# A change to a kernel

A Trainium2 kernel in raw Bass. Each change is traced through the code before it is run; then its result is given, and at the end why.

## The inputs

From the reference program:

~~~python
D_MODEL = 1024
BATCH = 1
SEQ = 2048
DEPTH = 1
DEC_BATCH = 1
DEC_SEQ = 32
PAST_LEN = 512
CHUNK = 64
PAST_CHUNKS = 8
ATT_WINDOW = PAST_CHUNKS * CHUNK
BAND = ATT_WINDOW + CHUNK
MIX_W = D_MODEL
ATT_W = MIX_W // 2
CONV_W = MIX_W - ATT_W
HEAD_DIM = 64
N_HEADS = ATT_W // HEAD_DIM
REL_CLIP = 128
N_REL = 2 * REL_CLIP + 1
CONV_WIDTH = 31
CONV_HIST = CONV_WIDTH - 1
D_FF = -(-8 * D_MODEL // (3 * 256)) * 256
PLE_DIM = 256
IN_COLS = 3 * ATT_W + 2 * CONV_W
EPS = 1e-6
NEG = -1e30
kernel_name = 'hybrid_chunk_attn_conformer_conv_step'
_drawn_inputs = setup_inputs
def setup_inputs(seed: int = 0) -> dict:
    key = jax.random.key(seed)
    ks = jax.random.split(key, 23)
    rows = min(ATT_WINDOW, PAST_LEN)
    def nrm(k, shape, scale):
        return jax.random.normal(k, shape, jnp.float32) * scale
    return {
        'x_prompt': nrm(ks[0], (BATCH, SEQ, D_MODEL), 1.0),
        'x_sample': nrm(ks[1], (DEC_BATCH, DEC_SEQ, D_MODEL), 1.0),
        'p_prompt': nrm(ks[2], (DEPTH, BATCH, SEQ, PLE_DIM), 1.0),
        'p_sample': nrm(ks[3], (DEPTH, DEC_BATCH, DEC_SEQ, PLE_DIM), 1.0),
        'cache_k': nrm(ks[4], (DEPTH, DEC_BATCH, rows, N_HEADS, HEAD_DIM), 1.0),
        'cache_v': nrm(ks[5], (DEPTH, DEC_BATCH, rows, N_HEADS, HEAD_DIM), 0.5),
        'state_conv': nrm(ks[6], (DEPTH, DEC_BATCH, CONV_HIST, CONV_W), 0.5),
        'g_mix': 1.0 + nrm(ks[7], (DEPTH, D_MODEL), 0.02),
        'w_in': nrm(ks[8], (DEPTH, D_MODEL, IN_COLS), D_MODEL ** -0.5),
        'q_gain': 1.0 + nrm(ks[9], (DEPTH, HEAD_DIM), 0.02),
        'k_gain': 1.0 + nrm(ks[10], (DEPTH, HEAD_DIM), 0.02),
        'rel_bias': nrm(ks[11], (DEPTH, N_HEADS, N_REL), 0.1),
        'conv_w': nrm(ks[12], (DEPTH, CONV_WIDTH, CONV_W), CONV_WIDTH ** -0.5),
        'conv_b': nrm(ks[13], (DEPTH, CONV_W), 0.01),
        'conv_ln_g': 1.0 + nrm(ks[14], (DEPTH, CONV_W), 0.02),
        'conv_ln_b': nrm(ks[15], (DEPTH, CONV_W), 0.01),
        'w_out': nrm(ks[16], (DEPTH, MIX_W, D_MODEL), MIX_W ** -0.5),
        'g_ffn': 1.0 + nrm(ks[17], (DEPTH, D_MODEL), 0.02),
        'w_gate_up': nrm(ks[18], (DEPTH, D_MODEL, 2 * D_FF), D_MODEL ** -0.5),
        'w_down': nrm(ks[19], (DEPTH, D_FF, D_MODEL), D_FF ** -0.5),
        'g_ple': 1.0 + nrm(ks[20], (DEPTH, D_MODEL), 0.02),
        'w_ple_gate': nrm(ks[21], (DEPTH, D_MODEL, D_MODEL), D_MODEL ** -0.5),
        'w_ple_proj': nrm(ks[22], (DEPTH, PLE_DIM, D_MODEL), PLE_DIM ** -0.5),
    }
def setup_inputs(seed=0):
    import zlib
    import numpy as np
    out = dict(_drawn_inputs(seed))
    spreads = {}
    factors = {'q_gain': 31.469,
     'rel_bias': 8.0,
     'conv_b': 7.398,
     'conv_ln_g': 6.148,
     'conv_ln_b': 25.997,
     'g_ffn': 4.444,
     'g_ple': 64.0}
    for name, (base, spread) in spreads.items():
        noise = np.random.default_rng([zlib.crc32(name.encode()), seed]).standard_normal(out[name].shape)
        drawn = base * np.exp(spread * noise) if base else spread * noise
        out[name] = __import__('jax').numpy.asarray(drawn.astype(out[name].dtype))
    for name, factor in factors.items():
        out[name] = (out[name] * factor).astype(out[name].dtype)
    return out
~~~

## The kernel

This version passes the check below. Parts that the changes do not touch are left out, as marked.

~~~python
from contextlib import ExitStack
import concourse.bass as bass
from concourse import mybir
F32 = mybir.dt.float32
F32R = mybir.dt.float32r
ACT = mybir.ActivationFunctionType
ALU = mybir.AluOpType
AX = mybir.AxisListType
P = 128
D = 1024
SEQ, DEC = 2048, 32
NT = SEQ + DEC
NB = 5
N = NT // NB
KD = D // P
AW = 512
CT = AW // P
HEADS, HD = 8, 64
CHUNK, PAST = 64, 512
TAPS, HIST = 31, 30
FF = 2816
KF = FF // P
PLE = 256
KP = PLE // P
EPS = 1e-6
NEG = -1e30
TG = 104
NG = N // TG
V_GMIX, V_GFFN, V_GPLE, V_GQ, V_GK, V_CB, V_LG, V_LB, V_CW = 0, 8, 16, 24, 25, 26, 30, 34, 38
NVEC = V_CW + CT * TAPS
GPAD = HIST + SEQ + HIST + DEC
BW = 5 * P
EXT = 767
ORDER = (1, 2, 3, 4, 0)
QKV = 12
def build(nc, t):
    with ExitStack() as ctx:
        def sb(name, shape, dt=F32, until=None):
            return (until or ctx).enter_context(nc.sbuf_tensor(name, shape, dt))
        def dram(name, shape, dt):
            return nc.dram_tensor(name, shape, dt, kind="Internal").ap()
        c = {
            "vec": sb("vec", [P, NVEC]), "ones": sb("ones", [P, P]), "ident": sb("ident", [P, P]),
            "eps": sb("eps", [P, 1]), "gq8": sb("gq8", [P, 1]),
            "y": sb("y", [P, CT, N]),
        }
        s = {
            "qh2": dram("qh2_d", (HEADS * P, NT), F32), "ql2": dram("ql2_d", (HEADS * P, NT), F32),
            "k2": dram("k2_d", (HEADS * P, NT), F32),
            "ck2": dram("ck2_d", (HEADS * P, PAST), F32), "cv2": dram("cv2_d", (PAST, HEADS * P), F32),
            "v2": dram("v2_d", (NT, HEADS * P), F32),
            "uh": dram("uh_d", ((NB - 1) * P, KD * N), F32), "ul": dram("ul_d", ((NB - 1) * P, KD * N), F32),
            "mh": dram("mh_d", (AW, NT), F32), "ml": dram("ml_d", (AW, NT), F32),
            "w_glu": dram("w_glu_lo", (8 * P, D), F32), "w_out": dram("w_out_lo", (D, D), F32), "w_gu": dram("w_gu_lo", (2 * FF, D), F32),
            "w_down": dram("w_down_lo", (D, FF), F32), "w_ple": dram("w_ple_lo", (D, D + PLE), F32),
        }
        c["x_in"] = [ctx.enter_context(nc.semaphore(f"x_in{k}")) for k in range(KD)]
        c["uh"], c["ul"] = (sb(n, [P, KD, N], F32R) for n in ("uh", "ul"))
        c["wres"] = sb("wres", [P, 2 * QKV, KD * P], F32R)
        c["x"], c["z8"] = (sb(n, [P, KD, N]) for n in ("x", "z8"))
        for n in ("mix_in", "first_in", "second_in", "first_split", "hi_done", "lo_done", "used", "cv_mm", "cv_xc",
                  "cv_sq", "cv_sd"):
            c[n] = ctx.enter_context(nc.semaphore(n))
        for n, k in (("w_in", 3), ("low_dma", 4), ("mix_out", 2), ("st_g", 2), ("st_qk", 2)):
            c[n] = [ctx.enter_context(nc.semaphore(f"{n}{q}")) for q in range(k)]
        c["psum"] = ctx.enter_context(nc.psum_tensor("psum", [P, 8, 512], F32))
        places(c)
        with ExitStack() as middle:
            c["rstd"] = sb("rstd", [P, NB, N], until=middle)
            for n in ("q_in0", "q_in1", "q_in2", "q_in3", *(f"kv_in{g}" for g in range(8)), "first_g", "bias_in0"):
                c[n] = middle.enter_context(nc.semaphore(n))
            each = (QKV // 3 + 3) * 16
            c["block"] = ctx.enter_context(nc.Block())
            project(nc, t, c, s)
            attend(nc, t, c, s, {"w_in": each, "hi_done": QKV + 8, "lo_done": QKV + 8, "used": NB * QKV + 6})
        GLUS = 8 * (NB - 1)
        finish(nc, t, c, s, {"w_in": each + 16 * GLUS // 2, "hi_done": QKV + 8 + GLUS, "lo_done": QKV + 16,
                             "used": NB * QKV + 8 + GLUS, "low_dma": [16 * GLUS // 2] * 2 + [0] * 2})
def places(c):
    w = c["wres"]
    def at(first, slots, pattern, **sizes):
        return w[:, first:first + slots, :].rearrange("p s e -> p (s e)").rearrange(pattern, **sizes)
    c["pth"] = at(4, 3, "p (a t q) -> p a t q", a=2, t=6)
    ends = at(7, 1, "p (x a q) -> p x a q", x=2, a=2)
    c["ath"], c["atl"] = ends[:, 0, :, :], ends[:, 1, :, :]
    c["k2"] = at(8, 4, "p (h n) -> p h n", h=2)
    c["v2"] = at(12, 4, "p (t h d) -> p t h d", h=2, d=P)
    c["qh2"] = at(16, 2, "p (s h q) -> p s h q", s=4, h=2)
    c["ql2"] = at(18, 2, "p (s h q) -> p s h q", s=4, h=2)
    c["ptl"] = at(20, 3, "p (a t q) -> p a t q", a=2, t=6)
    c["kc"] = at(23, 1, "p (h n) -> p h n", h=2)
    flat, x = w[:, :, :].rearrange("p s e -> p (s e)"), c["x"][:, :, :].rearrange("p k n -> p (k n)")
    half = KF // 2
    def tiles(v, first, count, width):
        return v[:, first:first + count * width].rearrange("p (k n) -> p k n", n=width)
    c["bias0"] = x[:, 2 * KD * P:2 * KD * P + 2 * BW].rearrange("p (h n) -> p h n", h=2)
    c["first_sd"] = x[:, KF * P:KF * P + N]
    c["f_raw"] = [tiles(x, first, half, P) for first in (0, half * P)]
    c["f_hi"] = [tiles(flat, first, half, P) for first in (16384, 19840)]
    c["f_lo"] = [tiles(flat, first, half, P) for first in (18432, 14848, 21248, 22656)]
    c["mh"], c["ml"] = (tiles(flat, first, KD, N) for first in (8192, 11520))
    hl = [*(half * N + f * N for f in range(8)), 17792, 24064]
    c["hh"] = lambda f: flat[:, f * N:(f + 1) * N]
    c["hl"] = lambda f: flat[:, hl[f]:hl[f] + N] if f < len(hl) else c["hl_last"][:, :]
def pair_rows(d, hp, c0, width):
    return d[hp * 2 * P:(hp + 1) * 2 * P, c0:c0 + width].rearrange("(hh p) n -> p hh n", hh=2)
def load_queries(sp, c, s, n):
    hp, g = divmod(n, 9)
    wd = DEC if g == 8 else 2 * P
    for dst, src in ((c["qh2"], s["qh2"]), (c["ql2"], s["ql2"])):
        sp.dma_start(dst[:, n % 4, :, 0:wd].bitcast(F32), pair_rows(src, hp, g * 2 * P, wd)).then_inc(c[f"q_in{n % 4}"], 16)
def biases(sp, t, hp, dst, arrived):
    ext = t["ext"]
    sp.dma_start(dst, bass.AP(ext.tensor, P - 1 + 2 * hp * P * EXT, [[EXT - 1, P], [P * EXT, 2], [1, BW]])).then_inc(arrived, 16)
def mix_load(sp, c, s, b):
    for dst, src in ((c["mh"], "mh"), (c["ml"], "ml")):
        sp.dma_start(dst[:, 0:CT, :].bitcast(F32),
                     s[src].rearrange("(k p) n -> p k n", p=P)[:, :, b * N:(b + 1) * N]).then_inc(c["mix_in"], 16)
def unit_rows(of, u):
    kind, half = u["kind"], KF // 2 * P
    if kind in "XY":
        cols = slice((kind == "Y") * CT * P, ((kind == "Y") + 1) * CT * P)
        return of["w_out"][2 * u["pair"] * P:2 * (u["pair"] + 1) * P, cols].rearrange("(m p) c -> p m c", p=P)
    if kind == "O":
        return of["w_out"][u["m"] * P:(u["m"] + 1) * P, :]
    if kind in "GU":
        r = 2 * (u["half"] * (KF // 2) + u["f"]) + (kind == "U")
        return of["w_gu"][r * P:(r + 1) * P, :]
    if kind == "D":
        return of["w_down"][u["m"] * P:(u["m"] + 1) * P, u["half"] * half:(u["half"] + 1) * half]
    return of["w_ple"][u["m"] * P:(u["m"] + 1) * P, :]
def unit_tiles(place, u, kts):
    if u["kind"] in "XY":
        return place[:, 0:kts, :].rearrange("p (m k) c -> p m (k c)", m=2)
    return place[:, 0:kts, :].rearrange("p k c -> p (k c)")
def load_chunk(sp, c, s, hp, g):
    c0, cols = g * 2 * P, slice(hp * 2 * P, (hp + 1) * 2 * P)
    sp.dma_start(c["k2"][:, :, c0:c0 + 2 * P].bitcast(F32), pair_rows(s["k2"], hp, c0, 2 * P)).then_inc(c[f"kv_in{g}"], 16)
    sp.dma_start(c["v2"][:, 2 * g:2 * g + 2, :, :].rearrange("p t h d -> p t (h d)").bitcast(F32),
                 s["v2"][c0:c0 + 2 * P, cols].rearrange("(t p) d -> p t d", p=P)).then_inc(c[f"kv_in{g}"], 16)
def passes(nc, out, w, u, kts, first, last):
    mm = None
    for n, (kw, ku) in enumerate(kts):
        for j, (wp, up) in enumerate(((0, 0), (0, 1), (1, 0))):
            mm = nc.tensor.matmul(out, w[wp](kw), u[up](ku), start=first and n == 0 and j == 0,
                                  stop=last and n == len(kts) - 1 and j == 2)
    return mm
def twins(d, m, x):
    return d[m * 2 * P:(m + 1) * 2 * P, :].rearrange("(p x) n -> x p n", x=2)[x]
def project(nc, t, c, s):
    QK, V0, NU, NC, NG0 = 8, 8, QKV, 16, 6
    PW = PAST // 2
    with ExitStack() as ctx:
        def sb(name, shape, dt=F32):
            return ctx.enter_context(nc.sbuf_tensor("a_" + name, shape, dt))
        def sem(name):
            return ctx.enter_context(nc.semaphore("a_" + name))
        vec, uh, ul, rstd = c["vec"], c["uh"], c["ul"], c["rstd"]
        pairs = c["wres"][:, :, :].rearrange("p (i x) (k c) -> p i x k c", x=2, c=P)
        w_hi, w_lo = pairs[:, :, 0, :, :], pairs[:, :, 1, :, :]
        room = sb("room", [P, 2, KD * P])
        later = rstd[:, 2:, :].rearrange("p b n -> p (b n)")[:, 0:KD * P]
        w_raw = [e.rearrange("p (k c) -> p k c", c=P) for e in (room[:, 0, :], room[:, 1, :], later)]
        znx = room[:, :, 0:2 * N].rearrange("p s (x n) -> p s x n", x=2).bitcast(F32R)
        x, zqk = c["x"], c["z8"]
        g_raw = x[:, :, :].rearrange("p k n -> p (k n)")[:, 0:3 * KD * P].rearrange("p (s e) -> p s e", s=3)
        first_sq = [zqk[:, 0, :], zqk[:, 1, :], zqk[:, 2, :], zqk[:, 3, :]] + [c["y"][:, e, :] for e in range(CT)]
        ssum = sb("ssum", [P, N])
        zn, zsq = c["y"][:, 0:2, :], c["y"][:, 2, :]
        zsh, zsl = sb("zsh", [P, 2, N], F32R), sb("zsl", [P, N], F32R)
        xsq = [c["y"][:, 3, :], sb("xsq", [P, N])[:, :]]
        r48, r48x = sb("r48", [48, N]), sb("r48x", [P, N], F32R)
        sel, selT = sb("sel", [P, 8, 48], F32R), sb("selT", [P, 8, P], F32R)
        early = zqk[:, 4:8, :].rearrange("p k n -> p (k n)")
        sel_f = early[:, 0:3 * P].rearrange("p (u r) -> p u r", r=48)
        selT_z = early[:, 3 * P:3 * P + 8 * P].rearrange("r (u p) -> r u p", p=P)
        selT_f = selT_z[0:16]
        z = sb("z", [P, 2, N])
        vt = sb("vt", [TG, NG, P])
        v2 = sb("v2", [TG, 2, NG, 4, HD], F32R)
        cr, cc = sb("cr", [P, PW]), sb("cc", [P, 2 * PW], F32R)
        zero = sb("zero", [P, CT, HIST])
        psum = c["psum"]
        ps_rs, ps_ss = psum[:, 0, :], psum[:, 1, :]
        ps_bc, ps_vt, acc = psum[:, 2:4, :], psum[:, 4:6, :], psum[:, 6:8, :]
        vec_in, made, filled, shaped, sel_in = (sem(n) for n in ("vec_in", "made", "filled", "shaped", "sel_in"))
        w_in, w_first, hi_first = c["w_in"], sem("w_first"), sem("hi_first")
        FIRST, REST = slice(0, 2 * P), slice(2 * P, KD * P)
        tanh_out, glu_out = sem("tanh_out"), sem("glu_out")
        sq_first = [sem("sq_first0"), sem("sq_first1")]
        hi_done, lo_done, used, u_read = c["hi_done"], c["lo_done"], c["used"], sem("u_read")
        x_first = c["x_in"]
        x_in, x_hi, x_lo, x_sq, x_add = sem("x_in"), sem("x_hi"), sem("x_lo"), sem("x_sq"), sem("x_add")
        rs_mm, rs_sd, rs = sem("rs_mm"), sem("rs_sd"), sem("rs")
        z_out, z_sq, zs_hi, zs_lo = sem("z_out"), sem("z_sq"), sem("zs_hi"), sem("zs_lo")
        ss_mm, ss_sd, ss_r, r_hi, r_lo = sem("ss_mm"), sem("ss_sd"), sem("ss_r"), sem("r_hi"), sem("r_lo")
        bc_mm, zn_out, znh_out, znl_out = sem("bc_mm"), sem("zn_out"), sem("znh_out"), sem("znl_out")
        v_tr, v_out, vh_out, vl_out = sem("v_tr"), sem("v_out"), sem("vh_out"), sem("vl_out")
        st_qk = c["st_qk"]
        st_u = sem("st_u")
        st_v, st_vt = [sem("st_v0"), sem("st_v1")], sem("st_vt")
        cr_in, cr_hi, cr_lo, st_cr = sem("cr_in"), sem("cr_hi"), sem("cr_lo"), sem("st_cr")
        passed = sem("passed")
        def kept(bi):
            return ORDER[bi] >= 3
        def qk_stored(bi, j):
            each = [64 if j % 2 == 0 else 32 if kept(e) else 16 for e in range(NB)]
            return CT * sum(each[:bi]) + (j // 2 + 1) * each[bi] if bi >= 0 else 0
        def vt_stored(bi, m):
            return 16 * (CT * sum(kept(e) for e in range(bi)) + m)
        def piece_at(bi, i):
            return 4 * (bi - 1) + (i - 2) // 2 if bi and i in (2, 4, 6, 8) else None
        units = [(bi, i) for bi in range(NB) for i in range(NU if bi < NB - 1 else NU + NG0)]
        def after(bi, i):
            return (bi, i - NU) if i >= NU else (bi - 1, i)
        def zn_at(bi, i):
            e, d = after(bi, i)
            tiles = [[0, 1], [2], [3, 4], [5], [6], [7]] if e == NB - 1 else [[j] for j in range(QK)]
            return [(e, j) for j in tiles[d]] if e >= 0 and d < len(tiles) else []
        def v_at(bi, i):
            if 10 <= i < NU:
                return (bi, i - 10)
            e, d = after(bi, i)
            return (e, d + 2) if d < 2 and e >= 0 else None
        def squares_at(bi, i):
            if bi + 1 == NB:
                return ()
            if bi == 0:
                return (0, 1, 2) if i == 3 else (i - 1,) if 4 <= i <= 8 else ()
            return ((0, 1, 2), (3, 4), (5, 6), (7,))[i - 3] if 3 <= i <= 6 else ()
        def summed_at(bi):
            return 9 if bi == 0 else 8
        def bank(bi, i):
            return ps_bc[:, i, 0:N] if bi == 0 and i < 2 else acc[:, i % 2, 0:N]
        def stored_at(bi, i):
            if bi + 1 == NB:
                return ()
            if bi == 0:
                return (2 * i - 14, 2 * i - 13) if 7 <= i <= 10 else ()
            return (i - 2,) if 2 <= i <= 9 else ()
        def place(i):
            return i if i < NU else (i - NU + 2) % 4
        block = c["block"]
        @block.sync
        def _(sp):
            def weights(i):
                if i >= 3:
                    sp.wait_ge(lo_done, i - 2)
                sp.dma_start(w_raw[i % 3].rearrange("p k c -> p (k c)"),
                             t["w_in"][i * P:(i + 1) * P, :]).then_inc(w_in[i % 3], 16)
            def store_qk(bi, j):
                b, m, q = ORDER[bi], j // 2, j % 2
                cols = slice(b * N, (b + 1) * N)
                sp.wait_ge(znl_out, bi * QK + j + 1)
                if q == 0:
                    for part, d in enumerate((s["qh2"], s["ql2"])):
                        for x_ in range(2):
                            sp.dma_start(twins(d, m, x_)[:, cols], znx[:, 0, part, :].bitcast(F32)).then_inc(st_qk[0], 16)
                else:
                    sp.dma_start(s["k2"][m * 2 * P:(m + 1) * 2 * P, cols].rearrange("(p x) n -> p x n", x=2),
                                 znx[:, 1, :, :].bitcast(F32)).then_inc(st_qk[1], 16)
                    if kept(bi):
                        sp.dma_start(t["o_k"][m * P:(m + 1) * P, cols], zn[:, 1, :]).then_inc(st_qk[1], 16)
            def store_v(bi, m):
                rows = slice(ORDER[bi] * N, (ORDER[bi] + 1) * N)
                sp.wait_ge(vl_out, bi * CT + m + 1)
                sp.dma_start(s["v2"][rows, m * 2 * P:(m + 1) * 2 * P].rearrange("(g p) d -> p g d", p=TG),
                             v2[:, m % 2, :, :, :].rearrange("p g x d -> p g (x d)").bitcast(F32)).then_inc(st_v[m % 2], 16)
                if kept(bi):
                    sp.wait_ge(v_out, vt_stored(bi, m) // 16 + 1)
                    sp.dma_start(t["o_v"][rows, m * P:(m + 1) * P].rearrange("(g p) d -> p g d", p=TG),
                                 vt[:, :, :]).then_inc(st_vt, 16)
            def store_u(bi, k):
                rows = slice((ORDER[bi] - 1) * P, ORDER[bi] * P)
                for d, u in ((s["uh"], uh), (s["ul"], ul)):
                    sp.dma_start(d[rows, k * N:(k + 1) * N], u[:, k, :].bitcast(F32)).then_inc(st_u, 16)
            def piece_in(e):
                if e:
# ... lines 279 to 295 left out
            def glu_store(m):
                sp.wait_ge(glu_out, m + 1)
                sp.dma_start(t["o_g"][m * P:(m + 1) * P, HIST:HIST + N], zqk[:, 2 * m, :]).then_inc(c["first_g"], 16)
# ... lines 299 to 308 left out
            for bi, i in units:
# ... lines 310 to 351 left out
                if i == NU + 4:
                    sp.wait_ge(lo_done, NU + 7)
                    sp.dma_start(g_raw[:, 0, :], t["w_in"][QKV * P:(QKV + 1) * P, :]).then_inc(w_in[0], 16)
                if i == NU + 3:
                    sp.wait_ge(lo_done, NU + 6)
                    biases(sp, t, 0, c["bias0"], c["bias_in0"])
# ... lines 358 to 368 left out
        def _(act):
# ... lines 370 to 377 left out
            def tanh(m):
                act.wait_ge(z_out, NB * NU + 2 * m + 2)
# ... lines 380 to 397 left out
            def square_z(bi, j):
                act.wait_ge(z_out, bi * NU + j + 1)
                if bi or j >= 2:
                    act.wait_ge(ss_mm, bi * QK + max(j - 1, 0))
                if bi or j:
                    act.wait_ge(zs_lo, bi * QK + j)
                nc.scalar.activation(zsq, zqk[:, j, :], ACT.Square).then_inc(z_sq, 1)
                act.wait_ge(z_sq, bi * QK + j + 1)
                nc.scalar.activation(zsh[:, j % 2, :], zsq, ACT.Copy).then_inc(zs_hi, 1)
# ... lines 407 to 489 left out
        def _(pool):
# ... lines 491 to 524 left out
            for bi in range(NB):
                for j in range(QK):
# ... lines 527 to 531 left out
                    pool.wait_ge(zs_hi, bi * QK + j + 1)
                    pool.wait_ge(ss_mm, bi * QK + j)
                    nc.gpsimd.tensor_tensor(zsl[:, :], zsq, zsh[:, j % 2, :].bitcast(F32),
                                            ALU.subtract).then_inc(zs_lo, 1)
# ... lines 536 to 545 left out
        def _(dve):
# ... lines 547 to 550 left out
            def z_low(j):
                dve.wait_ge(zs_hi, j + 1)
                if j:
                    dve.wait_ge(ss_mm, j)
                nc.vector.tensor_tensor(zsl[:, :], zsq, zsh[:, j % 2, :].bitcast(F32), ALU.subtract).then_inc(zs_lo, 1)
# ... lines 556 to 589 left out
            def evict(bi, i):
# ... lines 591 to 600 left out
                if i >= NU and i % 2 == 0:
                    nc.vector.scalar_tensor_tensor(dst, bank(bi, i), 0.5, rstd[:, bi, :], ALU.mult,
                                                   ALU.mult).then_inc(z_out, 1)
                    return
                nc.vector.tensor_tensor(dst, bank(bi, i), rstd[:, bi, :], ALU.mult).then_inc(z_out, 1)
# ... lines 606 to 652 left out
        def _(pe):
# ... lines 654 to 658 left out
            def sum_z(bi, j):
# ... lines 660 to 663 left out
                pe.wait_ge(zs_lo, bi * QK + j + 1)
# ... lines 665 to 672 left out
            def transposes(bi, m):
                pe.wait_ge(z_out, bi * NU + V0 + m + 1)
# ... lines 675 to 685 left out
            def unit(bi, i):
# ... lines 687 to 690 left out
                if bi or i >= 4:
                    pe.wait_ge(z_out, bi * NU + i - 1)
# ... lines 693 to 751 left out
def attend(nc, t, c, s, base):
# ... lines 753 to 758 left out
    with ExitStack() as ctx:
        def sb(name, shape, dt=F32):
            return ctx.enter_context(nc.sbuf_tensor("b_" + name, shape, dt))
        def sem(name):
            return ctx.enter_context(nc.semaphore("b_" + name))
# ... lines 764 to 782 left out
        psum = c["psum"]
        ps_s, ps_t, ps_o, acc = psum[:, 0:2, :], psum[:, 2:4, :], psum[:, 4:6, :], psum[:, 6:8, :]
        masked = sem("masked")
        bias_in = [c["bias_in0"], sem("bias_in1")]
        q_in = [c[f"q_in{k}"] for k in range(NS)]
        kv_in = [c[f"kv_in{k}"] for k in range(8)]
        cache_in = sem("cache_in")
        qk_done, sc_done, ex_done, rinv_done, tr_done = (sem(n) for n in (
            "qk_done", "sc_done", "ex_done", "rinv_done", "tr_done"))
        pth_done, ptl_done, pv_done = sem("pth_done"), sem("ptl_done"), sem("pv_done")
        rows_out, parts_out, osum_done, att_done, ath_done, atl_done = (sem(n) for n in (
            "rows_out", "parts_out", "osum_done", "att_done", "ath_done", "atl_done"))
        stored = c["mix_out"]
        w_in, hi_done, lo_done, used, u_read = c["w_in"], c["hi_done"], c["lo_done"], c["used"], sem("u_read")
        W0, H0, L0, U0 = base["w_in"], base["hi_done"], base["lo_done"], base["used"]
        low_dma, OWN = c["low_dma"], 10
        u_in = [sem(f"u_in{k}") for k in range(NX)]
        z_out, tanh_out, glu_out = sem("z_out"), sem("tanh_out"), sem("glu_out")
        st_g = c["st_g"]
        gw_in, cv_step = sem("gw_in"), sem("cv_step")
# ... lines 803 to 822 left out
        NK = NV * KD
        AHEAD, TAP0 = KD + KD // 2, 11
        steps = [AHEAD + (NK - AHEAD) * i // NU for i in range(NU + 1)]
        step_at = [max([-1] + [i for i in range(NU) if steps[i] <= e]) for e in range(NK)]
# ... lines 827 to 829 left out
        def reads_done(i):
            bounds = [KD] + steps
# ... lines 832 to 861 left out
        def _(sp):
# ... lines 863 to 870 left out
            def weights(v):
# ... lines 872 to 875 left out
                m = QKV + (v - 2) % 8
# ... lines 877 to 925 left out
            def first_loads(i):
# ... lines 927 to 932 left out
                elif i == 7:
                    for q in range(2):
                        sp.wait_ge(c["st_qk"][q], c["qk_stored"][q])
                    sp.wait_ge(c["first_g"], 16 * (CT - 1))
# ... lines 937 to 995 left out
        def _(dve):
# ... lines 997 to 1045 left out
            def evict(v):
# ... lines 1047 to 1049 left out
                if r == 0:
                    if p >= 2:
                        dve.wait_ge(st_g[p % 2], gates_stored(p - 2))
                    else:
                        dve.wait_ge(c["first_g"], 16 * (CT - 1))
                    nc.vector.scalar_tensor_tensor(z8[:, 2 * (p % 2), :], acc[:, 0, 0:N], 0.5, rs, ALU.mult,
                                                   ALU.mult).then_inc(z_out, 1)
                else:
                    nc.vector.tensor_tensor(z8[:, 2 * (p % 2) + 1, :], acc[:, 1, 0:N], rs, ALU.mult).then_inc(z_out, 1)
# ... lines 1059 to 1068 left out
            def gated(i):
                for v in units_done(i - 2):
                    if v % 2:
                        gate(v // 2)
                    if v + 2 < OWN:
                        weight_low(v + 2)
                for v in units_done(i - 1):
                    evict(v)
# ... lines 1077 to 1098 left out
            for i in range(NU):
# ... lines 1100 to 1111 left out
                gated(i)
                if 0 <= i - TAP0 < CT * TAPS:
                    tap(i - TAP0)
            gated(NU)
# ... lines 1116 to 1126 left out
            for i in range(NU + 1, NU + 3):
                gated(i)
        @block.scalar
        def _(act):
# ... lines 1131 to 1173 left out
            def tanh(p):
                act.wait_ge(z_out, 2 * p + 2)
                b = z8[:, 2 * (p % 2) + 1, :]
                nc.scalar.activation(b, b, ACT.Tanh, scale=0.5).then_inc(tanh_out, 1)
            def gated(i):
                for v in units_done(i - 1):
                    if v + 2 < NV:
                        weight_high(v + 2)
                for v in units_done(i - 2):
                    if v % 2:
                        tanh(v // 2)
            for i in range(2):
                exp(i)
            for i in range(NU):
# ... lines 1188 to 1197 left out
                gated(i)
# ... lines 1199 to 1203 left out
            for i in range(NU, NU + 2):
                gated(i)
# ... lines 1206 to 1209 left out
            for ct in range(CT):
                act.wait_ge(c["cv_xc"], ct + 1)
                nc.scalar.activation(z8[:, 4 + ct, :], y[:, ct, :], ACT.Square).then_inc(c["cv_sq"], 1)
            out_high(NP - 1)
            act.wait_ge(c["cv_mm"], 2)
            nc.scalar.activation(c["first_sd"], acc[:, 1, 0:N], ACT.Sqrt, scale=1.0 / AW,
                                 bias=c["eps"][:, :]).then_inc(c["cv_sd"], 1)
        @block.tensor
        def _(pe):
            def scores(i):
                u = us[i]
                mq, q0, n, g = u["mq"], u["q0"], u["n"], u["g"]
                hh, group = n % 2, n // 2
                sl, hp = group % NS, group // NG8
                if i == unit0[n] and hh == 0:
                    pe.wait_ge(q_in[sl], 32 * (group // NS + 1))
                    if g < 8:
                        pe.wait_ge(kv_in[g], 32 * (hp + 1))
                    else:
                        pe.wait_ge(cache_in, 64 * (hp + 1))
                if i >= 1:
                    pe.wait_ge(sc_done, i)
                half = u["w"] // 2
                at = u["tile0"] * P + g * 2 * PQ - PAST
                if g < 8:
                    runs = [(a, 0, k2[:, hh, at + a * half:at + (a + 1) * half]) for a in range(2)]
                else:
                    runs = [(0, 0, kc[:, hh, 0:half]), (1, 0, kc[:, hh, half:PAST]), (1, PAST - half, kn[:, hh, :])]
                for a, lo, keys in runs:
                    out = ps_s[0:mq, a, lo:lo + keys.shape[-1]]
                    nc.tensor.matmul(out, qh2[:, sl, hh, q0:q0 + mq], keys, start=True, stop=False)
                    mm = nc.tensor.matmul(out, ql2[:, sl, hh, q0:q0 + mq], keys, start=False, stop=True)
                mm.then_inc(qk_done, 1)
            def transposes(i):
                u = us[i]
                mq = u["mq"]
                pe.wait_ge(ex_done, i + 1)
                for part, tiles, steps_ in parts(u):
                    if i >= 1:
                        pe.wait_ge(ptl_done, 2 * i + part - 1)
                    for at, k in enumerate(tiles):
                        wd = u["keys"][k]
                        mm = nc.tensor.transpose(ps_t[0:wd, part, at * P:at * P + mq],
                                                 pr[0:mq, i % 3, k * P:k * P + wd], c["ident"][0:mq, 0:mq])
                    mm.then_inc(tr_done, steps_)
            def values(n, part):
                it = items[n]
                todo = products(it)
                count, q, g = len(todo), n % 2, it["g"]
                if part == 0:
                    if n >= 2:
                        pe.wait_ge(parts_out, 2 * n - 2)
                    if q:
                        pe.wait_ge(rows_out, n // 2 + 1)
                        if n > 1:
                            pe.wait_ge(att_done, n // 2)
                        for p in it["pairs"]:
                            mq, at = p["mq"], 2 * PQ + p["j"] * PQ
                            nc.tensor.transpose(ps_o[:, 1, at:at + mq], rinvs[0:mq, n // 2 % 2, p["j"], :],
                                                c["ident"][0:mq, 0:mq])
                    pe.wait_ge(ptl_done, 2 * (unit0[n] + per[n]))
                for x in range(count * part // per[n], count * (part + 1) // per[n]):
                    a, wd, q0, nq = todo[x]
                    rows = v2[0:wd, 2 * g - 4 + a, q, :] if g < 8 else vc[0:wd, a, q, :]
                    for j, pt in enumerate((pth, ptl)):
                        mm = nc.tensor.matmul(ps_o[:, q, q0:q0 + nq], rows, pt[0:wd, q, a, q0:q0 + nq],
                                              start=x == 0 and j == 0, stop=x == count - 1 and j == 1)
                if part == per[n] - 1:
                    mm.then_inc(pv_done, 1)
            def gated(e):
                v, k = divmod(e, KD)
                w = [lambda k_: w_hi[:, v % 2, k_, :], lambda k_: w_lo[:, v % 2, k_, :]]
                u = [lambda k_: uh[tile_of(v, k_) % NX], lambda k_: ul[tile_of(v, k_) % NX]]
                if k == 0:
                    if v < 2:
                        pe.wait_ge(lo_done, L0)
                    elif v < OWN:
                        pe.wait_ge(lo_done, L0 + v - 1)
                    else:
                        pe.wait_ge(hi_done, H0 + v - 1)
                        pe.wait_ge(low_dma[v % 2], 16 * (v // 2))
                    if v >= 2:
                        pe.wait_ge(z_out, v - 1)
                if v % 8 == 2:
                    e_ = tile_of(v, k)
                    pe.wait_ge(u_in[e_ % NX], 32 * ((e_ - KD) // NX + 1))
                mm = passes(nc, acc[:, v % 2, 0:N], w, u, [(k, k)], k == 0, k == KD - 1)
                if k == KD - 1:
                    mm.then_inc(used, 1)
                elif v % 8 == 1 and v < NV - 1:
# ... lines 1300 to 1307 stand in the diff
                for e in range(steps[i], steps[i + 1]):
                    gated(e)
                if i + 3 < NU:
                    scores(i + 3)
                if n:
                    j = us[i]["j"]
                    for part in range(per[n - 1] * j // per[n], per[n - 1] * (j + 1) // per[n]):
                        values(n - 1, part)
            pe.wait_ge(cv_step, CT * TAPS)
            pe.wait_ge(z_out, NV - 1)
            for ct in range(CT):
                mm = nc.tensor.matmul(acc[:, 0, 0:N], c["ones"][:, :], y[:, ct, :], start=ct == 0, stop=ct == CT - 1)
            mm.then_inc(c["cv_mm"], 1)
            for part in range(per[NI - 1]):
                values(NI - 1, part)
            pe.wait_ge(c["first_split"], 2)
            pe.wait_ge(c["mix_in"], 32)
            pe.wait_ge(ptl_done, 2 * NU)
            w = [lambda k: c["f_hi"][0][:, k, :], lambda k: c["f_lo"][0][:, k, :]]
            m = [lambda k: c["mh"][:, k, :], lambda k: c["ml"][:, k, :]]
            for e in range(2):
                mm = passes(nc, psum[:, 2 + e, 0:N], w, m, [(CT * e + k, k) for k in range(CT)], True, False)
                if e == 0:
                    pe.wait_ge(z_out, NV)
                    for ct in range(CT):
                        pe.wait_ge(c["cv_sq"], ct + 1)
                        sq = nc.tensor.matmul(acc[:, 1, 0:N], c["ones"][:, :], z8[:, 4 + ct, :], start=ct == 0, stop=ct == CT - 1)
                    sq.then_inc(c["cv_mm"], 1)
            mm.then_inc(used, 1)
def finish(nc, t, c, s, base):
    HF = KF // 2
    KE = KD + KP
    NTAP = CT * TAPS
    def block_units(b):
        us = []
        if b == 0:
            us += [{"kind": "X", "b": 0, "pair": q} for q in range(CT)]
        us += [{"kind": "Y", "b": b, "pair": q} for q in range(CT if b == 0 else 1)]
        us += [{"kind": "O", "b": b, "m": m} for m in range(2, KD) if b]
        for half in range(2):
            for f in range(HF):
                us += [{"kind": k, "b": b, "half": half, "f": f} for k in "GU"]
            us += [{"kind": "D", "b": b, "half": half, "m": m} for m in range(KD)]
        us.append({"kind": "P", "b": b, "m": 0})
        if b + 1 < NB:
            us.append({"kind": "X", "b": b + 1, "pair": 0})
        return us + [{"kind": "P", "b": b, "m": m} for m in range(1, KD)]
    units = [u for b in range(NB) for u in block_units(b)]
    NU = len(units)
    KTS = {"X": KD, "Y": KD, "O": KD, "G": KD, "U": KD, "D": HF, "P": KE}
    at, count, newest, turn = {}, 0, {}, 0
    for v, u in enumerate(units):
        kind = u["kind"]
        u["kts"] = KTS[kind]
        if kind in "XY":
            first = {0: 2, 1: 0, 2: 4, 3: 6}[u["pair"]]
            u["banks"] = [first, first + 1]
        elif kind == "P":
            u["banks"] = [u["m"] % (2 if u["b"] + 1 < NB else 4)]
        else:
            if kind == "O" and u["m"] == 2:
                turn = 0
            u["banks"] = [turn % 4]
            turn += 1
        u["free"] = max([newest.get(k, 0) for k in u["banks"] + ([4 + u["m"] % 2] if kind == "P" else [])])
        u["left0"] = count
        if kind != "X":
            for k in u["banks"]:
                count += 1
                newest[k] = count
        at[kind, u["b"], u.get("half", 0), u.get("m", u.get("f", u.get("pair")))] = v
    def unit_at(kind, b, m, half=0):
        return at[kind, b, half, m]
    split = {v: n for n, v in enumerate(v for v in range(NU) if units[v]["b"] == 0)}
    def first_tile(u):
        return u["kind"] == "G" and u["half"] == u["f"] == 0 or u["kind"] == "P" and u["m"] == 0
    def split_ahead(u):
        return u["b"] == 0 and u["kind"] == "G" and first_tile(u)
    def last_tile(u):
        return u["kind"] == "O" and u["m"] == KD - 1 or u["kind"] == "Y" and u["pair"] == CT - 1
    def low_count(v):
        return base["low_dma"][v % 4] + 16 * (v // 4 + 1)
    with ExitStack() as ctx:
        def sb(name, shape, dt=F32):
            return ctx.enter_context(nc.sbuf_tensor("c_" + name, shape, dt))
        def sem(name):
            return ctx.enter_context(nc.semaphore("c_" + name))
# ... lines 1395 to 1406 left out
        psum = c["psum"]
        acc, ps_c, ps_n = psum, psum[:, 6, :], psum[:, 7, :]
        x_in, mix_in = c["x_in"], c["mix_in"]
        w_in, hi_done, lo_done, used = c["w_in"], c["hi_done"], c["lo_done"], c["used"]
        W0, H0, L0, U0 = base["w_in"], base["hi_done"], base["lo_done"], base["used"]
        low_dma, D0 = c["low_dma"], base["low_dma"]
        p_in, p_hi, p_lo, gw_in = (sem(n) for n in ("p_in", "p_hi", "p_lo", "gw_in"))
        left = sem("left")
        u_hi, u_lo, sq_out, sum_out = (sem(n) for n in ("u_hi", "u_lo", "sq_out", "sum_out"))
        n_mm, n_sd, n_r = sem("n_mm"), sem("n_sd"), sem("n_r")
        sig_out, gs_out, hid_out, hid_hi, hid_lo = (sem(n) for n in (
            "sig_out", "gs_out", "hid_out", "hid_hi", "hid_lo"))
        e_out, y_out = sem("e_out"), sem("y_out")
        stored = [sem("stored0"), sem("stored1")]
        tap, gate_in = sem("tap"), sem("gate_in")
        HALVES = [slice(0, N // 2), slice(N // 2, N)]
        cv_mm, cv_xc, cv_sq, cv_sd = (c["cv_" + n] for n in ("mm", "xc", "sq", "sd"))
        cv_sum, cv_r, cv_xn, cv_aff, cv_sig, cv_out, cv_hi, cv_lo = (sem("cv_" + n) for n in (
# ... lines 1425 to 1950 left out
~~~

## The check

Each version is built for the chip and then run in the instruction-level simulator with its race detector on. The run must end, and the outputs must be finite and agree with the reference within bounds. A version can fail by a data race, a semaphore race, a deadlock, NaN or inf, wrong values, a read of memory that it has not written, or a refusal by the build. The simulator fills memory that was never written with NaN and refuses most reads of bytes that still belong to an earlier tile.

## Change 1, to the kernel above

~~~diff
--- before.py
+++ after.py
@@ -1300,8 +1300,8 @@
                     mm.then_inc(u_read, 1)
             for i in range(3):
                 scores(i)
-            for e in range(KD, steps[0]):
-                gated(e)
+                for e in range(KD + i, KD + i + 1 if i < 2 else steps[0]):
+                    gated(e)
             for i in range(NU):
                 n = us[i]["n"]
                 transposes(i)
~~~

### Trace

1. The diff has one hunk, on the PE queue in `attend`. The loop `for e in range(KD, steps[0]): gated(e)` moves from after the three opening `scores` calls to inside them. It touches `acc` (PSUM banks 6 and 7), `ps_s` (banks 0 and 1), the weight pair of v=1, the tiles `uh`/`ul`, and the semaphores `lo_done`, `u_read`, `used`, `qk_done`, `sc_done`, `q_in`, `kv_in`.

2. Trip counts. KD=8, AHEAD=8+4=12 and steps[0]=12. The conditional is the second argument of `range`: i=0 gives range(8,9), i=1 gives range(9,10), and i=2 gives range(10,12). The new order is s0, g8, s1, g9, s2, g10, g11; the old one was s0, s1, s2, g8 to g11. Each e from 8 to 11 runs once, so no call is lost or doubled.

3. Counts. For e=8..11, divmod gives v=1 and k=0..3. None has k==KD-1, so `used` is not raised here. Each raises `u_read` once through `elif v % 8 == 1`, in the same e order. `qk_done` rises once per `scores`, in the same order. Final values are unchanged.

4. Could the queue block on itself? g8 waits `pe.wait_ge(lo_done, L0)` with L0=QKV+8=20. `attend` receives 20 as the base already reached by `project`, and DVE's own `weight_low(v + 2)` starts with v=2. So 20 does not need s1 or s2. s1 waits `sc_done` 1, which comes from s0's `qk_done`, raised before g8. No cycle appears in the printed lines.

5. Accumulation groups. v=1 opens with start at k=0 in bank 7 and stays open while s1 and s2 write banks 0 and 1. The Trainium skill's PSUM page confines the clearing of written bits to the output's own bank, so the open sum survives.

6. Who last used bank 7, and what orders g8 after that use? In `project`, `bank(bi, i)` gives `acc[:, i % 2, 0:N]`; the last unit there with index 1, which is bank 7, is (4,17). DVE reads it in `evict(4,17)`, raising `z_out` to 4*12+17+1=66.

7. Waits before g8 that might cover 66. In `gated`, v=1 meets only `lo_done`; the line `if v >= 2: pe.wait_ge(z_out, v - 1)` skips v=1, and that is `attend`'s own semaphore besides. In `unit`, `pe.wait_ge(z_out, bi * NU + i - 1)` for i=17 asks 64, and a following unit numbered 18 would ask 65. Neither reaches 66.

8. What covered it before the change? s1 waits `sc_done` 1 and s2 waits `sc_done` 2. The engine raising `sc_done` is in a left-out part. If it is DVE, that increment follows all of `project`'s DVE stream in a strict FIFO, the eviction of unit 17 included. Then the old g8 stood behind it twice. In the new order g8 stands behind s0 only, where `if i >= 1` skips the `sc_done` wait.

9. Can `lo_done` 20 stand in? Low part 20 belongs to weight 19, with place(19)=(19-12+2)%4=1. That pair was last read by unit 15, so its rewrite needs unit 15 finished, not unit 17 evicted. The engine and position of that split are not printed, so no order with `evict(4,17)` follows.

10. Can s0's loads stand in? s0 waits `q_in[0]` 32 and `kv_in[0]` 32. SP's `glu_store(2)` waits `glu_out` 3, which follows `tanh(2)` on `z_out` 66. A load issued behind that store would carry the order. `load_queries` and `load_chunk` write slots 8 to 19 of `wres`, freed by early units, and their semaphores are made in `build` beside `bias_in0`, which `project` itself loads. Whether they are issued before or after `glu_store(2)` is left out; the printed lines do not close it.

11. Remaining places. Weights of v=1 are guarded by `lo_done` 20. The `uh`/`ul` tiles are block 0's, reloaded only after `u_read`. A load using `u_read` as proof that s1 or s2 finished would lose that proof, but no such line is printed. The g10 and g11 calls come after s2 and its `sc_done` 2, as before.

12. Weighing. The counts, the queue order and the open group hold. The weak place is g8 with start in bank 7, whose printed ordering after the DVE read of unit 17 came through `sc_done`, now met only after g8. In practice the read is likely long finished, but a race detector asks for an ordering. The PSUM page also makes one bank and quadrant touched by two engines at once a collision. The likeliest failure is an unordered PSUM access; a pass remains possible if an unseen `project` wait supplies the order.

Verdict before the run: it fails with a data race (chance of passing: 42 in 100).

### Result

The version failed with a data race.

~~~text
PsumBankConflict: PSUM bank conflict (core 0): PE WRITE(psum) and the earlier DVE READ(psum) both use PSUM bank 7, partitions 0-31, and nothing orders them: the earlier instruction is DVE instruction #279 and engine PE is only synchronized with DVE instructions through #275.
Prior Instruction I-2006 : DVE TensorTensor wait:S[used]>=66 out=[dt.float32@z8_set+2080:[[3328, 128], [1, 416]]] in=[dt.float32@psum_set+3584:[[4096, 128], [1, 416]], dt.float32@rstd_set+1664:[[2080, 128], [1, 416]]] op=AluOpType.mult  update:S[a_z_out]++1
Current Instruction I-8389 :  PE Matmult wait:S[lo_done]>=20 out=[dt.float32@psum_set+3584:[[4096, 128], [1, 416]]] in=[dt.float32r@uh_set:[[3328, 128], [1, 416]], dt.float32r@wres_set+2048:[[24576, 128], [1, 128]]] start_tensor_calc=True stop_tensor_calc=False tile_size=(128, 128) tile_position=(0, 0) 
~~~

## Trying a fix

Step 8 found it. DVE #279 is `evict(4,17)`, reading bank 7; I-8389 is g8, held only by `lo_done` 20, with PE synchronized through #275. The repair puts `sc_done` 1, likely raised by DVE after #279, before g8, in time for the bank's first write.

~~~diff
--- before.py
+++ after.py
@@ -1301,4 +1301,6 @@
             for i in range(3):
                 scores(i)
+                if i == 0:
+                    pe.wait_ge(sc_done, 1)
                 for e in range(KD + i, KD + i + 1 if i < 2 else steps[0]):
                     gated(e)
~~~

`sc_done` 1 needs s0's `qk_done`, already issued, and nothing from g8, since s1 took the same wait before any of these calls in the passing version. It adds no increment, and the order s0, g8, s1, g9, s2 stays. The risks are that `sc_done` is not raised by DVE, or that a left-out load takes `u_read` as proof of s1 or s2. Both look small. Chance of passing: 88 in 100.

The patched version passed the check.

The run confirms that `sc_done` 1 orders g8 behind the bank 7 read; its raiser was a guess at left-out lines. The patched version was not run on a chip. "Held only by `lo_done` 20" is false: s0's `q_in[0]` and `kv_in[0]` waits also precede g8. The patch cures the race but orders more than needed: g8 can no longer overlap the work between s0 and `sc_done` 1. A wait before g8 for `first_g` at `16 * (CT - 1)` might serve instead, if `glu_out` 3 follows `tanh(2)`; it rests on left-out lines and was not run.

## Why change 1 failed

A matmul that starts a group in a bank needs a wait that covers the other engine's last read of that bank in the quadrants it writes, here one left by `project`. Before the change, the `sc_done` waits of s1 and s2 stood in front of g8. The passing run shows that the first of them is enough.

On a chip, the Trainium skill's PSUM page says TensorE writing and VectorE reading one bank and quadrant at once raises an error and spoils data. Whether they would overlap in time was not run.

The trace in hindsight. The forecast was right. Steps 6 to 8 decided it, and they hold. Step 8 rested on the left-out engine of `sc_done`; the patched version passes with `sc_done` 1 in front of g8, which bears out that this wait carries the order. Step 10 rested on the left-out place of the loads, and the first result settles its doubt: the loads that `scores(0)` waits for did not carry the order. Step 9 stopped at "no order follows", and the result agrees that `lo_done` 20 gives none for that eviction.

To carry over. When a matmul is moved ahead of other work on the PE queue, find the last reads and writes by other engines of its PSUM bank in the quadrants it writes, the previous phase's included, and check that the waits still in front of it cover them; waits in the calls it overtook may have been its only order.
